# A change to a kernel

A Trainium2 kernel in Tile for eight cores. Each change is traced through the code before it is run; then its result is given, and at the end why.

## The inputs

From the reference program:

~~~python
D_MODEL = 2048
BATCH = 1
SEQ = 256
DEPTH = 2
HEAD_DIM = 128
GRID_W = 64
Q_BLOCK = 128
ROPE_THETA = 10000.0
EPS = 1e-6
A_HEADS = 4
A_KV_HEADS = 2
B_HEADS = 4
B_NOPE = 128
B_ROPE = 64
B_V = HEAD_DIM
B_Q_RANK = 384
B_KV_RANK = 256
C_HEADS = 4
C_KV_HEADS = 2
WINDOW = 128
D_HEADS = 4
D_HALF = HEAD_DIM // 2
N_BUCKETS = 32
MAX_DISTANCE = 128
N_BIAS_HEADS = C_HEADS + D_HEADS
D_FF = 4 * D_MODEL
N_MOD = 6
SPLIT_SIZES = (A_HEADS * HEAD_DIM, A_KV_HEADS * HEAD_DIM, A_KV_HEADS * HEAD_DIM,
               B_Q_RANK, B_KV_RANK, B_ROPE,
               C_HEADS * HEAD_DIM, C_KV_HEADS * HEAD_DIM, C_KV_HEADS * HEAD_DIM,
               D_HEADS * HEAD_DIM, D_HEADS * HEAD_DIM, D_HEADS * HEAD_DIM)
IN_COLS = sum(SPLIT_SIZES)
SPLIT_POINTS = tuple(int(v) for v in np.cumsum(SPLIT_SIZES)[:-1])
MIX_WIDTH = (A_HEADS + B_HEADS + C_HEADS + D_HEADS) * HEAD_DIM
kernel_name = 'hybrid_parallel_head_group_encoder'
_drawn_inputs = setup_float32
def setup_float32(seed: int = 0) -> dict:
    key = jax.random.key(0)
    ks = jax.random.split(key, 21)
    def nrm(k, shape, scale):
        return jax.random.normal(k, shape, jnp.float32) * scale
    def gain(k, shape):
        return 1.0 + 0.02 * jax.random.normal(k, shape, jnp.float32)
    return {
        'x': nrm(ks[0], (BATCH, SEQ, D_MODEL), 1.0),
        'c': nrm(ks[1], (BATCH, D_MODEL), 1.0),
        'w_ada': nrm(ks[2], (DEPTH, D_MODEL, N_MOD * D_MODEL), 0.5 * D_MODEL ** -0.5),
        'b_ada': nrm(ks[3], (DEPTH, N_MOD * D_MODEL), 0.02),
        'norm1': gain(ks[4], (DEPTH, D_MODEL)),
        'w_in': nrm(ks[5], (DEPTH, D_MODEL, IN_COLS), D_MODEL ** -0.5),
        'a_q_norm': gain(ks[6], (DEPTH, HEAD_DIM)),
        'a_k_norm': gain(ks[7], (DEPTH, HEAD_DIM)),
        'b_q_norm': gain(ks[8], (DEPTH, B_Q_RANK)),
        'b_kv_norm': gain(ks[9], (DEPTH, B_KV_RANK)),
        'b_w_uq': nrm(ks[10], (DEPTH, B_Q_RANK, B_HEADS * (B_NOPE + B_ROPE)), B_Q_RANK ** -0.5),
        'b_w_ukv': nrm(ks[11], (DEPTH, B_KV_RANK, B_HEADS * (B_NOPE + B_V)), B_KV_RANK ** -0.5),
        'c_sink': nrm(ks[12], (DEPTH, C_HEADS), 1.0),
        'd_lambda': nrm(ks[13], (DEPTH, 4, D_HALF), 0.1),
        'd_sub_norm': gain(ks[14], (DEPTH, HEAD_DIM)),
        'w_out': nrm(ks[15], (DEPTH, MIX_WIDTH, D_MODEL), MIX_WIDTH ** -0.5),
        'norm2': gain(ks[16], (DEPTH, D_MODEL)),
        'w_ff1': nrm(ks[17], (DEPTH, D_MODEL, D_FF), D_MODEL ** -0.5),
        'w_ff2': nrm(ks[18], (DEPTH, D_FF, D_MODEL), D_FF ** -0.5),
        'rel_bias': nrm(ks[19], (N_BUCKETS, N_BIAS_HEADS), 0.5),
        'final_norm': gain(ks[20], (D_MODEL,)),
    }
def setup_float32(seed=0):
    import zlib
    import numpy as np
    out = dict(_drawn_inputs(seed))
    spreads = {}
    factors = {'norm1': 8.0,
     'a_q_norm': 8.0,
     'a_k_norm': 8.0,
     'b_q_norm': 8.0,
     'b_kv_norm': 8.0,
     'b_w_uq': 2.945,
     'c_sink': 8.0,
     'd_lambda': 8.0,
     'd_sub_norm': 8.0,
     'norm2': 4.598,
     'final_norm': 2.866}
    for name, (base, spread) in spreads.items():
        noise = np.random.default_rng([zlib.crc32(name.encode()), seed]).standard_normal(out[name].shape)
        drawn = base * np.exp(spread * noise) if base else spread * noise
        out[name] = __import__('jax').numpy.asarray(drawn.astype(out[name].dtype))
    for name, factor in factors.items():
        out[name] = (out[name] * factor).astype(out[name].dtype)
    return out
def setup_inputs():
    return {k: jnp.asarray(v).astype(jnp.bfloat16) for k, v in setup_float32(0).items()}
~~~

## The kernel

This version passes the check below. Parts that the changes do not touch are left out, as marked.

~~~python
import math
import contextlib
import ml_dtypes
import numpy as np
import concourse.bass as bass
import concourse.tile as tile
from concourse import mybir
F32 = mybir.dt.float32
BF = mybir.dt.bfloat16
FH = mybir.dt.float16
FR = mybir.dt.float32r
AF = mybir.ActivationFunctionType
ALU = mybir.AluOpType
AX = mybir.AxisListType
ET = mybir.EngineType
MUL, ADD, SUB, MAX = ALU.mult, ALU.add, ALU.subtract, ALU.max
GROUPS = [list(range(8))]
RANK = ("core_a", "core_b", "hbm")
EPS = 1e-6
RING = 9
CH = (0, 320, 576, 704, 128, 448)
NEG = -1.0e30
def input_shard_spec():
    return {
        "x": (None, None, RANK),
        "w_out": (None, None, RANK),
        "w_ff1": (None, None, RANK),
        "w_ff2": (None, RANK, None),
    }
def _bucket(rel):
    starts = [0, 1, 2, 3, 4, 5, 6, 7, 8, 12, 16, 23, 32, 46, 64, 91]
    n = abs(rel)
    b = max(i for i, s in enumerate(starts) if n >= s)
    return b + (16 if rel > 0 else 0)
# ... lines 35 to 44 left out
    def ang(pos):
        a = pos.astype(np.float32)[:, None] * inv[None, :]
        return np.concatenate([a, a], 1).T
    axial = np.concatenate([ang(tok // 64), ang(tok % 64)], 0)
    seq = np.concatenate([ang(tok), ang(tok)], 0)
    rope = np.stack([np.stack([np.cos(a), np.sin(a)], 1) for a in (axial, seq)]).astype(np.float32)
# ... lines 51 to 56 left out
    return oh.astype(b16), mask.astype(b16), rope, np.concatenate([np.eye(128, dtype=np.float32), rot], 1)
def kernel(tc, ins, outs):
    nc = tc.nc
    V, S, T, G, SP = nc.vector, nc.scalar, nc.tensor, nc.gpsimd, nc.sync
# ... lines 61 to 64 left out
    rope_d = nc.inline_tensor(rope_np, name="ropetab")
    eye_d = nc.inline_tensor(eye_np, name="eyemat")
    scratch = nc.dram_tensor("bias_scratch", [2, 128, 512], BF)
# ... lines 68 to 73 left out
    sp_pid = SP.snap(SP.partition_id())
# ... lines 75 to 79 left out
    def column(base, b, c, d, ac, dd, top):
        v = base + (sp_type & 1) * b + (sp_type >> 1) * c + is_d * d + (sp_sub - sub_bd) * ac + sub_d * dd
        return nc.s_assert_within(SP.snap(v), 0, top, skip_runtime_bounds_check_because="the eight ranks' columns are fixed and all lie in w_in")
    win_cols = (
        (column(512, 896, 1728, -384, 128, 256, 3968), 320),
        (column(768, 512, 1728, 256, 128, 256, 4032), 256),
        (column(0, 1024, 1728, 1024, 256, 256, 4032), 256),
    )
    gp_pid = G.snap(G.partition_id())
    es = contextlib.ExitStack()
    with es:
# ... lines 91 to 105 left out
        xin = act.tile([128, 256], FR, name="f0")[:].bitcast(BF).rearrange("p (t f) -> p t f", t=2)
        SP.dma_start(out=xin, in_=ins["x"][0].rearrange("(t p) f -> p t f", p=128))
        eyerot = const.tile([128, 256], F32, name="eyerot")
        SP.dma_start(out=eyerot[:], in_=eye_d[:, :])
        identf, rotf = eyerot[:, 0:128], eyerot[:, 128:256]
        PC = const.tile([16, 128], BF, name="PC")
        S.dma_start(out=PC[:], in_=ins["c"][0].rearrange("(k p) -> k p", p=128))
        ssx = const.tile([128, 2], F32, name="ssx")
        junk = act.tile([128, 256], FR, name="f1")[:].bitcast(BF)[:, 0:256]
        for t in range(2):
            S.activation(junk, xin[:, t, :], AF.Square, accum_out=ssx[:, t:t + 1])
        PA = const.tile([32, 256], BF, name="PA")
        S.dma_start(out=PA[0:12, :], in_=ins["b_ada"].rearrange("l (m f) -> (l m) f", m=6)[:, bass.ds(ac_pid * 256, 256)])
        S.dma_start(out=PA[12:14, :], in_=ins["norm1"][:, bass.ds(ac_pid * 256, 256)])
        S.dma_start(out=PA[14:16, :], in_=ins["norm2"][:, bass.ds(ac_pid * 256, 256)])
        S.dma_start(out=PA[16:17, :], in_=ins["final_norm"].rearrange("(o f) -> o f", o=1)[:, bass.ds(ac_pid * 256, 256)])
        PB = const.tile([16, 128], BF, name="PB")
        rope = const.tile([128, 2, 256], F32, name="rope")
        dl = const.tile([128, 2, 4, 64], BF, name="dl")
        csk = const.tile([128, 2, 2], BF, name="csk")
        rb = const.tile([33, 2], BF, name="rb")
        ohb = act.tile([128, 256], FR, name="f2")[0:33].bitcast(BF)
        def late_loads(part):
            ld = lambda o, i: G.dma_start(out=o, in_=i)
            if part == 0:
                ld(ohb, oh_d[:, :])
                ld(rb[0:32, :], ins["rel_bias"][:, bass.ds((gp_pid & 3) * 2, 2)])
                ld(rb[32:33, :], mask_d[:, bass.ds((gp_pid & 3) * 2, 2)])
                ld(rope[:], rope_d[bass.ds((gp_pid >> 1) & 1, 1), :, :, :].rearrange("o p c t -> (o p) c t"))
                return
            ld(PB[0:2, :], ins["a_q_norm"][:, :])
            ld(PB[2:4, :], ins["a_k_norm"][:, :])
            ld(PB[4:10, :], ins["b_q_norm"].rearrange("l (k p) -> (l k) p", p=128))
            ld(PB[10:14, :], ins["b_kv_norm"].rearrange("l (k p) -> (l k) p", p=128))
            ld(PB[14:16, :], ins["d_sub_norm"][:, :])
            ld(dl[:].rearrange("p a b c -> p (a b c)"), ins["d_lambda"].rearrange("l a b -> (l a b)").partition_broadcast(128))
            for l in range(2):
                ld(csk[:, l, :], ins["c_sink"][l, bass.ds((gp_pid & 1) * 2, 2)].partition_broadcast(128))
        def behind(later, earlier):
            tc.add_manual_dep(later.ins, earlier.ins.name, mybir.DependencyInfo(mybir.DependencyClass.NoSync, mybir.DependencyReason.DATA), reason="order")
        hist = []
        gate = []
        def after(i, earlier, reason):
            tc.add_manual_dep(i.ins, earlier, mybir.DependencyInfo(mybir.DependencyClass.Sync, mybir.DependencyReason.DATA), reason=reason)
        def wdma(dst, src, size, limit=990):
            i = SP.dma_start(out=dst, in_=src)
            if gate:
                after(i, gate.pop(), "sent")
            total = size
            for e, n in reversed(hist):
                total += n
                if total > limit:
                    after(i, e.ins.name, "pace")
                    break
            hist.append((i, size))
            return i
        def pieces(n, first=3):
            a = 0
            while a < n:
                b = n if n - a < 2 * first else a + first
                yield slice(a, b), b - a
                a = b
# ... lines 168 to 175 left out
        def load_ada(l, m):
            t = ring.tile([128, 16, 256], BF, name="wslot")
            src = ins["w_ada"][l].rearrange("(k p) n -> p k n", p=128)
            for h, n in pieces(16, 8 if l == 0 and m < 2 else 3):
                wdma(t[:, h, :], src[:, h, bass.ds(sp_pid * 256 + m * 2048, 256)], 64 * n, 1600 if l == 0 and m < 2 else 990)
            adaT[l][m] = t
        def load_win(l):
            t = win_pool.tile([128, 16, 832], BF, name="win")
            uq = win_pool.tile([128, 3, 384], BF, name="uq")
            ukv = win_pool.tile([128, 2, 512], BF, name="ukv")
            wiT[l], uqT[l], ukvT[l] = t, uq, ukv
            src = ins["w_in"][l].rearrange("(k p) n -> p k n", p=128)
            dst = 0
            for i, (so, n) in enumerate(win_cols):
                for h, m in pieces(16, 3 if l else 5):
                    d = wdma(t[:, h, dst:dst + n], src[:, h, bass.ds(so, n)], n * m // 4, 990 if l else 1600)
                    if l == 0 and i == 1 and h.start == 0:
                        after(d, h_sent.ins.name, "sent")
                dst += n
            wdma(ukv[:], ins["b_w_ukv"][l].rearrange("(k p) n -> p k n", p=128)[:, :, bass.ds(sp_sub * 512, 512)], 256)
            wdma(uq[:], ins["b_w_uq"][l].rearrange("(k p) n -> p k n", p=128)[:, :, bass.ds(sp_sub * 384, 384)], 288)
        def rope_rows(l, later=None):
            uqrT[l] = win_pool.tile([128, 3, 128], BF, name="uqr")
            for h in range(2):
                i = G.tensor_copy(uqrT[l][:, :, h * 64:h * 64 + 64], uqT[l][:, :, h * 192 + 128:h * 192 + 192])
                if later is not None:
                    behind(i, later)
        def load_wout(l):
            t = ring.tile([128, 16, 256], BF, name="wslot")
            src = ins["w_out"][l].rearrange("(k p) n -> p k n", p=128)
            for h, n in pieces(16):
                wdma(t[:, h, :], src[:, h, :], 64 * n)
            woT[l] = t
        def load_ff1(l):
            src = ins["w_ff1"][l].rearrange("(k p) n -> p k n", p=128)
            for c in range(4):
                t = ring.tile([128, 16, 256], BF, name="wslot")
                for h, n in pieces(16):
                    wdma(t[:, h, :], src[:, h, c * 256:c * 256 + 256], 64 * n)
                f1T[l][c] = t
        def load_ff2(l, cs_):
            src = ins["w_ff2"][l].rearrange("(k p) n -> p k n", p=128)
            for c in cs_:
                t = ring.tile([128, 8, 512], BF, name="wslot")
                for h, n in pieces(8, 1):
                    wdma(t[:, h, :], src[:, h, c * 512:c * 512 + 512], 128 * n)
                f2T[l][c] = t
        onesf = const.tile([128, 128], F32, name="onesf")
        V.memset(onesf[:], 1.0)
        onesr = const.tile([128, 128], FR, name="onesr")
        V.memset(onesr[:].bitcast(F32), 1.0)
        epsc = const.tile([128, 1], F32, name="epsc")
        V.memset(epsc[:], EPS)
        summed, paired = [None], [None]
        def tok_sumsq(xt):
            sq = tmp.tile([128, 256], FR, name="sqa")[:].rearrange("p (a b) -> p a b", a=2)
            S.activation(sq, xt[:], AF.Square)
            ps = pp.tile([128, 2], F32, name="mp")
            for j in range(2):
                summed[0] = T.matmul(ps[:], lhsT=sq[:, j, :], rhs=onesr[:, 0:2], start=(j == 0), stop=(j == 1))
            return ps
        def put_pair(dst, ps):
            V.tensor_copy(dst[:, 0:1], ps[:, 0:1])
            paired[0] = V.tensor_tensor(dst[:, 1:2], ps[:, 0:1], dst[:, 0:1], SUB)
        def logms(src, dst):
            V.tensor_reduce(dst, src, axis=AX.XY, op=ADD)
            S.activation(dst, dst, AF.Ln, bias=epsc[:], scale=1.0 / 2048)
        def row_of(col, o, later=None):
            dg = tmp.tile([128, 128], F32, name="diag")
            d = V.tensor_scalar(dg[:], identf, col, None, MUL)
            ps = sp_.tile([128, 128], F32, name="sp")
            i = T.matmul(ps[:], lhsT=onesf[:], rhs=dg[:], start=True, stop=True)
            if later is not None:
                behind(i, later)
            V.tensor_copy(o, ps[:])
            return d
        st_all = const.tile([128, 8, 4], BF, name="st_all")
        st_pay = const.tile([128, 2, 2], BF, name="st_pay")
        V.tensor_copy(st_pay[:, :, 0], ssx[:])
        V.tensor_tensor(st_pay[:, :, 1], ssx[:], st_pay[:, :, 0], SUB)
        load_ada(0, 1)
        with tc.collective(replica_groups=GROUPS, shared_outs=[st_all[:]], sems=1) as cc:
            inc = cc.remote_dma_broadcast_einops(st_all[:], st_pay[:].rearrange("p a b -> p (a b)"), remote_sem=cc.sems[0], repeat="R p f -> S p R f")
            gate.append(cc.last_trigger.ins.name)
            late_loads(0)
            late_loads(1)
            cc.wait_inc(cc.sems[0], inc, acquire=[st_all[:]])
        load_ada(0, 0)
        ident = const.tile([128, 128], BF, name="ident")
        V.tensor_copy(ident[:], identf)
        identh = const.tile([128, 128], FH, name="identh")
        V.tensor_copy(identh[:], identf)
        identh2 = const.tile([128, 256], FH, name="identh2")
        V.tensor_copy(identh2[:], eyerot[:])
        pcT_ps = pp.tile([128, 16], BF, name="mp")
        T.transpose(pcT_ps[:], PC[:], ident[0:16, 0:16])
        cc_ = sm.tile([128, 16], F32, name="cc_")
        V.tensor_copy(cc_[:], pcT_ps[:])
        e = sm.tile([128, 16], F32, name="silu_e")
# ... lines 275 to 277 left out
        cs = const.tile([128, 16, 2], BF, name="cs")
        V.tensor_tensor(e[:], cc_[:], e[:], MUL)
        V.tensor_copy(cs[:, :, 0], e[:])
        V.tensor_tensor(cs[:, :, 1], e[:], cs[:, :, 0], SUB)
        xs = []
        for t in range(2):
            xt = xp.tile([128, 2, 128], F32, name=f"x{t}")
            pt_ = sp_.tile([128, 2, 128], BF, name="sp")
            for j in range(2):
                T.transpose(pt_[:, j, :], xin[:, t, j * 128:j * 128 + 128], ident[:])
            V.tensor_copy(xt[:], pt_[:])
            xs.append(xt)
        pac = const.tile([128, 2, 17], F32, name="pac")
        pac_ps = pp.tile([128, 2, 18], BF, name="mp")
# ... lines 292 to 294 left out
        identr = const.tile([128, 128], FR, name="identr")
        V.tensor_copy(identr[:], identf)
        rotr = const.tile([128, 128], FR, name="rotr")
        V.tensor_copy(rotr[:], rotf)
        dup = const.tile([64, 2, 2, 64], FR, name="dup")
        V.tensor_copy(dup[:, 0], eyerot[0:64, 0:64].unsqueeze(1).to_broadcast([64, 2, 64]))
        V.tensor_copy(dup[:, 1], eyerot[0:64, 128:192].unsqueeze(1).to_broadcast([64, 2, 64]))
        pays = [ex.tile([128, 260], FH, name=f"pay{t}") for t in range(2)]
        for t in range(2):
            V.memset(pays[t][:], 0.0)
        pad = sp_.tile([128, 2], F32, name="sp")
        for i in range(20):
            T.matmul(pad[:], lhsT=identh[:], rhs=identh2[:, 0:2], start=True, stop=True)
        mods = {(l, m): const.tile([128, 2], F32, name=f"mod{l}_{m}") for l in range(2) for m in range(6)}
        def ada(l, m, after=None):
            ps = pp.tile([128, 2, 2], F32, name="mp")
            w = adaT[l][m]
            for j in range(2):
                for k in range(16):
                    i = T.matmul(ps[:, j, :], lhsT=w[:, k, j * 128:j * 128 + 128], rhs=cs[:, k, :], start=(k == 0), stop=(k == 15))
                    if after is not None and j == 0 and k == 0:
                        behind(i, after)
            o = mods[l, m]
            V.tensor_reduce(o[:], ps[:], axis=AX.X, op=ADD)
            V.tensor_tensor(o[:], o[:], pac[:, :, l * 6 + m], ADD)
            return o
        def gain(l, m, ncol, after=None):
            s = ada(l, m, after)
            V.scalar_tensor_tensor(s[:], s[:], 1.0, pac[:, :, ncol], ADD, MUL)
            return s
        def send(cc, i, dst, src, **pat):
            inc = cc.remote_dma_broadcast_einops(dst, src if isinstance(src, bass.AP) else src[:], remote_sem=cc.sems[i], **pat)
            cc.wait_inc(cc.sems[i], inc, acquire=[dst])
        AG = dict(repeat="R p f -> S p R f")
        A2A = dict(rearrange="R p S f -> S p R f")
        def gbuf():
            return ex.tile([128, 2, 8, 260], FH, name="g")
        def norm_payload(t, xt, g, shift, later=None):
            pay = pays[t]
            ps = pp.tile([128, 2], F32, name="mp")
            sq = tmp.tile([128, 256], FR, name="sqa")[:].rearrange("p (a b) -> p a b", a=2)
            for j in range(2):
                S.activation(sq[:, j, :], xt[:, j, :], AF.Square)
                summed[0] = T.matmul(ps[:], lhsT=sq[:, j, :], rhs=onesr[:, 0:2], start=(j == 0), stop=(j == 1))
                if later is not None and j == 1:
                    behind(summed[0], later)
                V.scalar_tensor_tensor(pay[:, j * 129:j * 129 + 128], xt[:, j, :], g[:, j:j + 1], rs0[t][:], MUL, MUL)
                V.tensor_copy(pay[:, j * 129 + 128:j * 129 + 129], shift[:, j:j + 1])
            put_pair(pay[:, 258:260].bitcast(BF), ps)
            return pay
        def ratio(t, gt):
            c = sm.tile([128, 1], F32, name="lr")
            logms(gt[:, t, :, 258:260].bitcast(BF), c[:])
            S.activation(c[:], c[:], AF.Exp, bias=hl0[:, t:t + 1], scale=-0.5)
            return c
        def zmm(ps, gt, t, lhs, earlier=None):
            for k in range(16):
                o = (k % 2) * 129
                last = T.matmul(ps[:, 0:129], lhsT=lhs(k), rhs=gt[:, t, k // 2, o:o + 129], start=(k == 0), stop=(k == 15))
                if earlier is not None and k == 0:
                    behind(last, earlier)
            return last
        def zmm2(ps, gt, lhs):
            for k in range(16):
                o = (k % 2) * 129
                last = T.matmul(ps[:, 0:258].rearrange("p (a b) -> p a b", a=2), lhsT=lhs(k), rhs=gt[:, :, k // 2, o:o + 129], start=(k == 0), stop=(k == 15))
            return last
        class Proj:
            def __init__(self, l, gt):
                self.l, self.gt, self.last = l, gt, None
                self.rr = act.tile([128, 2, 128], F32, name="rr")
            def mm(self, c, t=None, rows=128, off=None, bank=None, earlier=None):
                w = wiT[self.l]
                pool, tag = bank or (zp, "z")
                ps = pool.tile([128, 512], F32, name=tag)[:]
                off = CH[c] if off is None else off
                lhs = lambda k: w[:, k, off:off + rows]
                self.last = zmm2(ps[0:rows], self.gt, lhs) if t is None else zmm(ps, self.gt, t, lhs, earlier)
                return ps
            def drain(self, ps, c, t, out_, eng="act", also=None):
                copy = S.copy if eng == "act" else V.tensor_copy
                n = out_.shape[0]
                ps, zb = ps[0:n], held["zb"][0:n, c:c + 1]
                if t is None:
                    src, rr = ps[:, 0:258].rearrange("p (a b) -> p a b", a=2)[:, :, 0:128], self.rr[0:n]
                    out_ = out_.rearrange("p (a b) -> p a b", a=2)
                else:
                    src, rr = ps[:, 0:128], self.rr[:, t, :]
                if self.l == 0:
# ... lines 384 to 389 left out
                z = tmp.tile([128, 256], F32, name="zt2")[0:n]
                zv = z.rearrange("p (a b) -> p a b", a=2) if t is None else z[:, 0:128]
                scaled = V.tensor_tensor(zv, src, rr, MUL)
                if also is not None:
                    V.tensor_scalar(also[0][:, t * 128:t * 128 + 128], zv, zb, also[1], ADD, MUL)
                if eng == "act":
                    S.activation(out_, zv, AF.Identity, bias=zb)
                else:
                    V.tensor_scalar(out_, zv, zb, None, ADD)
                return [scaled]
            def row(self, t):
                row_of(ratio(t, self.gt)[:], self.rr[:, t, :], self.last)
            def early(self, folded, paired):
                half = lambda c: held["z", c][:, 0:128]
                ps = [self.mm(c, 0) for c in range(2)]
                self.row(0)
                for c in range(2):
                    self.drain(ps[c], c, 0, half(c), eng="act" if c else "dve")
                self.drain(self.mm(2, 0, bank=(lp, "lg")), 2, 0, half(2), eng="act")
                for i in self.drain(self.mm(3, 0, bank=(lp, "lg"), earlier=folded), 3, 0, half(3), eng="act"):
                    behind(i, paired)
            def run(self, arm):
                def step(c, t=None, ps=None):
                    o = arm.sixth if c == 5 else held["z", c][:]
                    if t is not None:
                        o = o[:, t * 128:t * 128 + 128]
                    if ps is None:
                        ps = self.mm(c, t, *(arm.sixth_at if c == 5 else ()))
                    self.count += 1
                    self.drain(ps, c, t, o, "act" if self.count % 2 or c in arm.scaled else "dve", arm.scaled.get(c))
                    arm.after(c)
# ... lines 421 to 433 left out
        def hold():
            held.clear()
            for i in range(5):
                held["z", i] = act.tile([128, 256], FR, name=f"zc{i}")
            held["mods"] = pp.tile([128, 3, 2, 2], F32, name="mp")
            held["zb"] = act.tile([128, 8], F32, name="zb")
            held["v"] = act.tile([128, 2, 2, 128], FH, name="vtok")
            held["c"] = act.tile([128, 8], F32, name="cols")
        def fa(i, w=256):
            return act.tile([128, w], FR, name=f"f{i}")
        def hc(i):
            return held["c"][:, i:i + 1]
        def tr_tok(src, dst):
            ps = sp_.tile([128, 128], FH, name="sp")
            T.transpose(ps[:], src, identh[:])
            V.tensor_copy(dst, ps[:])
        def squares(srcs):
            sqs = []
            for i, s in enumerate(srcs):
                q = tmp.tile([128, 256], FR, name="sqa") if i < 2 else fa(9)
                S.activation(q[:], s, AF.Square)
                sqs.append(q)
            return sqs
        def norm_row(srcs, n):
            ps = sp_.tile([128, 256], F32, name="sp")
            sqs = squares(srcs)
            for i, q in enumerate(sqs):
                T.matmul(ps[:], lhsT=onesr[:], rhs=q[:], start=(i == 0), stop=(i == len(sqs) - 1))
            rn = tmp.tile([128, 256], F32, name="rn")
            S.activation(rn[:], ps[:], AF.Ln, bias=epsc[:], scale=1.0 / n)
            S.activation(rn[:], rn[:], AF.Exp, scale=-0.5)
            return rn
        def norm_col(srcs, n, post, c, bank=None):
            pool, tag = bank or (sp_, "sp")
            ps = pool.tile([128, 2, 2], F32, name=tag)
            sqs = squares(srcs)
            for t in range(2):
                for i, q in enumerate(sqs):
                    T.matmul(ps[:, t, :], lhsT=q[:, t * 128:t * 128 + 128], rhs=onesr[:, 0:2], start=(i == 0), stop=(i == len(sqs) - 1))
            S.activation(c, ps[:, :, 0], AF.Ln, bias=epsc[:], scale=1.0 / n)
            S.activation(c, c, AF.Exp, scale=-0.5)
            V.tensor_scalar(c, c, post, None, MUL)
        def rope_mix(src, cos, rmat, full=None):
            ps = sp_.tile([128, 256], F32, name="sp")
            T.matmul(ps[:], lhsT=rmat, rhs=src, start=True, stop=True)
            a = tmp.tile([128, 256], F32, name="ra")
            b = tmp.tile([128, 256], F32, name="rb_")
            V.tensor_tensor(a[:], src if full is None else full, cos, MUL)
            V.tensor_tensor(b[:], ps[:], rope[:, 1, :], MUL)
            return a, b
        def softmax(lgs, scales, sink=None, mult=1.0):
            n = len(lgs)
            mx = sm.tile([128, 2 * n], F32, name=f"mx{n}")
            nm = sm.tile([128, 2 * n], F32, name=f"nm{n}")
            su = sm.tile([128, 2 * n], F32, name=f"su{n}")
            ps = []
            for i, lg in enumerate(lgs):
# ... lines 491 to 499 left out
                p = tmp.tile([128, 2, 256], FH, name=f"p{i}")
# ... lines 501 to 504 left out
            if sink is not None:
                e_ = sm.tile([128, 2], F32, name="es")
# ... lines 507 to 511 left out
        def pv(ps, su, v, banks, where):
            n = len(ps)
            pool, tag = banks
            tp = [pool.tile([128, 512], F32, name=tag)[:, 0:256] for _ in range(2)]
            dg = {}
            for k in range(2 * n):
                dg[k] = tmp.tile([128, 128], FH, name=f"dg{k}")
# ... lines 519 to 523 left out
            pt = tmp.tile([128, 2, 256], FH, name="pt")
# ... lines 525 to 527 left out
            o = pool.tile([128, 512], F32, name=tag)
# ... lines 529 to 532 left out
        BANKS = (((sp_, "sp"), (pp, "op")), ((zp, "z"), (lp, "lg")))
        class Arm:
            def __init__(self, l, proj, po):
                self.l, self.po, self.proj = l, po, proj
                self.v = held["v"]
                self.z = [held["z", c] for c in range(5)]
                self.setup()
                proj.run(self)
                self.project()
            def vrow(self, t, j, src):
                vt = tmp.tile([128, 128], FH, name="vt")
                V.tensor_copy(vt[:], src)
                tr_tok(vt[:], self.v[:, t, j, :])
            whole = halves = (0, 2, 3, 1)
            scaled = {}
            def after(self, c):
                pass
            def setup(self):
                pass
            def late(self):
                pass
            def put(self, j, o):
                V.tensor_copy(self.po[:, :, j * 128:j * 128 + 128], o[:, 0:256].rearrange("p (a b) -> p a b", a=2))
            def mods(self):
                for i, m in enumerate((2, 3, 4)):
                    for j in range(2):
                        for k in range(16):
                            mm = T.matmul(held["mods"][:, i, j, :], lhsT=adaT[self.l][m][:, k, j * 128:j * 128 + 128], rhs=cs[:, k, :], start=(k == 0), stop=(k == 15))
                            if i == j == k == 0:
                                behind(mm, self.scored)
            def attend(self):
                lgs = [lp.tile([128, 512], F32, name="lg")[:].rearrange("p (a b) -> p a b", a=2) for j in range(2)]
                for j in range(2):
                    self.scores(j, lgs[j])
                self.late()
                sms = [softmax([lgs[j]], self.scales(j), self.sink(j), self.mult) for j in range(2)]
                self.mods()
                for j in range(2):
                    self.put(j, pv(*sms[j], lambda kb: self.vtok(j, kb), *BANKS[j]))
            mult = 1.0
            def scales(self, j):
                return None
            def sink(self, j):
                return None
            def vtok(self, j, kb):
                return self.v[:, kb, j, :]
        class ArmA(Arm):
            def setup(self):
                l = self.l
                self.gc, self.gr = [], []
                for i, col in enumerate((l, 2 + l)):
                    gc = fa(i)
                    V.tensor_scalar(gc[:], rope[:, 0, :], pbc[:, col:col + 1], None, MUL)
                    gr = act.tile([128, 128], FR, name=f"gr{i}")
                    V.tensor_scalar(gr[:], rotf, pbc[:, col:col + 1], None, MUL)
                    self.gc.append(gc)
                    self.gr.append(gr)
                self.k = fa(2)
# ... lines 591 to 606 left out
            def scores(self, j, lg):
                for qb in range(2):
                    self.scored = T.matmul(lg[:, qb, :], lhsT=self.q[j][:, qb * 128:qb * 128 + 128], rhs=self.k[:], start=True, stop=True)
            def scales(self, j):
                return held["c"][:, 2 * j:2 * j + 2]
            def vtok(self, j, kb):
                return self.v[:, kb, 0, :]
        def scale_bias(l, mult):
            if l == 0:
                for j in range(2):
                    V.tensor_scalar(biasr[j][:], bias[j][:], mult, None, MUL)
        class ArmC(Arm):
            mult = 128 ** -0.5
            def project(self):
                for t in range(2):
                    self.vrow(t, 0, self.z[1][:, t * 128:t * 128 + 128])
            def scores(self, j, lg):
                if j == 0:
                    scale_bias(self.l, 128 ** 0.5)
                T.matmul(lg.rearrange("p a b -> p (a b)"), lhsT=identr[:], rhs=biasr[j][:].rearrange("p a b -> p (a b)"), start=True, stop=False)
                for qb in range(2):
                    self.scored = T.matmul(lg[:, qb, :], lhsT=self.z[2 + j][:, qb * 128:qb * 128 + 128], rhs=self.z[0][:], start=False, stop=(qb == 1))
            def sink(self, j):
                return sinkf[:, self.l, j:j + 1]
            def vtok(self, j, kb):
                return self.v[:, kb, 0, :]
        class ArmD(Arm):
            whole, halves, sixth_at = (0, 4, 1, 5, 2, 3), (0, 1, 4, 5, 2, 3), (128, 448)
            def setup(self):
                l = self.l
                self.sixth = fa(4)[:]
                self.nlam, self.sg = hc(4), hc(5)
                V.tensor_scalar(self.nlam, lam[:, l:l + 1], -1.0, None, MUL)
                V.tensor_scalar(self.sg, pbc[:, 14 + l:15 + l], 1.0 - lam_init[l], None, MUL)
                self.q = [self.z[0], self.z[4]]
                self.k = [self.z[1], self.sixth]
                self.sms = []
                scale_bias(self.l, 8.0)
            def after(self, c):
                if c == (4 if self.l else 5):
                    self.score(0)
                if c == 2:
                    self.score(1)
                if c in (2, 3):
                    for t in range(2):
                        self.vrow(t, c - 2, self.z[c][:, t * 128:t * 128 + 128])
            def project(self):
                pass
            def score(self, j):
                lgs = [pool.tile([128, 512], F32, name=tag)[:].rearrange("p (a b) -> p a b", a=2) for pool, tag in ([(lp, "lg")] * 2 if j == 0 else [(pp, "op"), (sp_, "sp")])]
                for lg in lgs:
                    T.matmul(lg.rearrange("p a b -> p (a b)"), lhsT=identr[:], rhs=biasr[j][:].rearrange("p a b -> p (a b)"), start=True, stop=False)
                for qb in range(2):
                    for i, lg in enumerate(lgs):
                        h = slice(i * 64, i * 64 + 64)
                        self.scored = T.matmul(lg[:, qb, :], lhsT=self.q[j][h, qb * 128:qb * 128 + 128], rhs=self.k[j][h, :], start=False, stop=(qb == 1))
                ps, su = softmax(lgs, None, None, 0.125)
                V.tensor_scalar(su[:, 2:4], su[:, 2:4], self.nlam, None, MUL)
                self.sms.append((ps, su))
            def attend(self):
                sms = self.sms
                self.mods()
                os_ = [pv(*sms[j], lambda kb: self.v[:, kb, j, :], *(((zp, "z"), (lp, "lg")), ((zp, "z"), (lp, "lg")))[j]) for j in range(2)]
                for j in range(2):
                    o = os_[j][:, 0:256]
                    rn = norm_row([o], 128)
                    V.scalar_tensor_tensor(self.po[:, :, j * 128:j * 128 + 128], o.rearrange("p (a b) -> p a b", a=2), self.sg, rn[:].rearrange("p (a b) -> p a b", a=2), MUL, MUL)
        class ArmB(Arm):
            whole, halves, sixth_at = (0, 4, 5, 1, 2, 3), (1, 2, 3, 0, 4, 5), (64, 256)
            def setup(self):
                l = self.l
                self.sixth = fa(4)[0:64]
                self.lat = [act.tile([128, 256], FH, name=f"lat{c}") for c in range(5)]
                self.scaled = {}
                for i, c in enumerate((2, 3, 1)):
                    g = pbc[:, 4 + 3 * l + i:5 + 3 * l + i]
                    self.scaled[c] = self.lat[i][:], g
                    if l:
                        V.tensor_scalar(self.lat[i][:, 0:128], self.z[c][:, 0:128], g, None, MUL)
                self.kr = fa(2)
                self.kn = [fa(0), fa(1)]
            def project(self):
# ... lines 689 to 694 left out
                bank = lambda: sp_.tile([128, 256], F32, name="sp")
# ... lines 696 to 698 left out
                rn = tmp.tile([128, 256], F32, name="rn")
                S.activation(rn[:], ps[:], AF.Ln, bias=epsc[:], scale=1.0 / 256)
                S.activation(rn[:], rn[:], AF.Exp, scale=-0.5)
                kz = pp.tile([128, 512], F32, name="op")
                for i in range(2):
                    T.matmul(kz[:, i * 256:i * 256 + 256], lhsT=dup[:, i, :, :].rearrange("p a b -> p (a b)"), rhs=krz, start=True, stop=True)
                a = [tmp.tile([128, 256], F32, name="ra") for _ in range(2)]
                b = [tmp.tile([128, 256], F32, name="rb_") for _ in range(2)]
# ... lines 707 to 721 left out
                qz_ = lp.tile([128, 512], F32, name="lg")
# ... lines 723 to 732 left out
            def late(self):
                l = self.l
                ukv, lat = ukvT[l], self.lat
                lf = [self.z[2][:], self.z[3][:], self.z[1][:]]
                norm_col(lf, 384, 192 ** -0.5, held["c"][:, 0:2], (zp, "z"))
                for t in range(2):
                    ps = zp.tile([128, 512], F32, name="z")[:, 0:256]
                    for k in range(2):
                        T.matmul(ps.rearrange("p (a b) -> p a b", a=2), lhsT=lat[3 + k][:, t * 128:t * 128 + 128], rhs=ukv[:, k, :].rearrange("p (h c) -> p h c", h=2)[:, :, 128:256], start=(k == 0), stop=(k == 1))
                    S.copy(self.v[:, t, :, :].rearrange("p a b -> p (a b)"), ps)
            def scores(self, j, lg):
                for qb in range(2):
                    c = slice(qb * 128, qb * 128 + 128)
                    T.matmul(lg[:, qb, :], lhsT=self.qn[j][:, c], rhs=self.kn[j][:], start=True, stop=False)
                    self.scored = T.matmul(lg[:, qb, :], lhsT=qz[j][:, c], rhs=self.kr[:], start=False, stop=True)
            def scales(self, j):
                return held["c"][:, 0:2]
        def warm(n, rhs, later=None):
            ps = sp_.tile([128, 512], F32, name="sp")
            for i in range(n):
                mm = T.matmul(ps[:].rearrange("p (a b) -> p a b", a=2), lhsT=identh[:], rhs=rhs.unsqueeze(1).to_broadcast([128, 2, 256]), start=True, stop=True)
                if later is not None and i == 0:
                    behind(mm, later)
        lm0 = const.tile([128, 2], F32, name="lm0")
        r0 = sm.tile([128, 2], F32, name="r0")
# ... lines 758 to 761 left out
        hl0 = const.tile([128, 2], F32, name="hl0")
        S.mul(hl0[:], lm0[:], 0.5)
        rs0 = [const.tile([128, 128], F32, name=f"rs0_{t}") for t in range(2)]
        rps = sp_.tile([128, 2, 128], F32, name="sp")
        for t in range(2):
            dg = tmp.tile([128, 128], F32, name="diag")
# ... lines 768 to 770 left out
        for t in range(2):
            h = tmp.tile([128, 256], F32, name="ra")[:].rearrange("p (a b) -> p a b", a=2)
            V.tensor_tensor(h, xs[t][:], rps[:, t, :].unsqueeze(1).to_broadcast([128, 2, 128]), MUL)
            hs.append(h)
        bias = [const.tile([128, 2, 256], BF, name=f"bias{h}") for h in range(2)]
        biasr = [const.tile([128, 2, 256], FR, name=f"biasr{h}") for h in range(2)]
        bss = []
        rbb = const.tile([33, 2, 128], BF, name="rbb")
        V.tensor_copy(rbb[:], rb[:].unsqueeze(2).to_broadcast([33, 2, 128]))
        for h in range(2):
            bp = lp.tile([128, 512], F32, name="lg")
            T.matmul(bp[:], lhsT=rbb[:, h, :], rhs=ohb, start=True, stop=True)
            bs = tmp.tile([128, 2, 256], FH, name="pt")[:].rearrange("p a b -> p (a b)").bitcast(BF)
            S.copy(bs, bp[:])
            bss.append(bs)
        g1 = gain(0, 1, 12)
        sh1 = ada(0, 0)
        gts = gbuf()
        with tc.collective(replica_groups=GROUPS, shared_outs=[gts[:]], sems=2) as cc:
            for t in range(2):
                pay = pays[t]
                V.tensor_scalar(pay[:, 0:128], hs[t][:, 0, :], g1[:, 0:1], sh1[:, 0:1], MUL, ADD)
                S.activation(pay[:, 129:257], hs[t][:, 1, :], AF.Identity, scale=g1[:, 1:2], bias=sh1[:, 1:2])
                send(cc, t, gts[:, t], pay, **AG)
            h_sent = cc.last_trigger
        load_win(0)
        for t in range(2):
            S.copy(rs0[t][:], rps[:, t, :])
        for h in range(2):
            G.dma_start(out=scratch[h], in_=bss[h])
        for h in range(2):
            for qb in range(2):
                a = scratch[h]
                src = bass.AP(tensor=a.tensor, offset=h * 65536 + 255 - 128 * qb, ap=[[511, 128], [1, 256]])
                G.dma_start(out=bias[h][:, qb, :], in_=src)
        pbT_ps = pp.tile([128, 16], BF, name="mp")
        T.transpose(pbT_ps[:], PB[:], ident[0:16, 0:16])
        pbc = const.tile([128, 16], F32, name="pbc")
        V.tensor_copy(pbc[:], pbT_ps[:])
        warm(6, pays[1][:, 0:256])
        lam = const.tile([128, 2], F32, name="lam")
        lam_init = [0.8 - 0.6 * math.exp(-0.3 * l) for l in range(2)]
        for l in range(2):
            pr = sm.tile([128, 2, 64], F32, name="lamp")
            V.tensor_tensor(pr[:, 0, :], dl[:, l, 0, :], dl[:, l, 1, :], MUL)
            V.tensor_tensor(pr[:, 1, :], dl[:, l, 2, :], dl[:, l, 3, :], MUL)
            ls = sm.tile([128, 2], F32, name="lams")
            V.tensor_reduce(ls[:], pr[:], axis=AX.X, op=ADD)
            S.activation(ls[:], ls[:], AF.Exp)
            V.tensor_tensor(lam[:, l:l + 1], ls[:, 0:1], ls[:, 1:2], SUB)
            V.tensor_scalar(lam[:, l:l + 1], lam[:, l:l + 1], lam_init[l], None, ADD)
        sinkf = const.tile([128, 2, 2], F32, name="sinkf")
        V.tensor_copy(sinkf[:], csk[:])
        qz = [const.tile([128, 256], FR, name=f"qz{j}") for j in range(2)]
# ... lines 825 to 828 left out
        for l in range(2):
# ... lines 830 to 834 left out
            po = act.tile([128, 2, 256], FH, name="po")
            hold()
            proj = Proj(l, gts)
            if l:
                proj.early(folded[0], paired[0])
            for arm in tc.Switch(idx, 4):
                (ArmA, ArmB, ArmC, ArmD)[arm](l, proj, po).attend()
                warm(((16, 12, 14, 13), (34, 10, 32, 12))[l][arm], identh2[:], self_last[0])
            ots = [ex.tile([128, 8, 256], FH, name=f"o{t}") for t in range(2)]
            gt2 = gbuf()
            with tc.collective(replica_groups=GROUPS, shared_outs=[b[:] for b in ots] + [gt2[:]], sems=4) as cc:
                send(cc, 0, ots[0][:], po[:, 0], **AG)
                send(cc, 1, ots[1][:], po[:, 1], **AG)
                gate.append(cc.last_trigger.ins.name)
                if l == 0:
# ... lines 850 to 853 left out
                m3 = act.tile([128, 3, 2], F32, name="m3")
# ... lines 855 to 859 left out
                for t in range(2):
                    ps = [zp.tile([128, 512], F32, name="z") if t == 0 else lp.tile([128, 512], F32, name="lg") for _ in range(2)]
                    x2 = xp.tile([128, 2, 128], F32, name=f"x{t}")
# ... lines 863 to 874 left out
            us = act.tile([128, 8, 2, 128], FH, name="u")
            ub = act.tile([128, 8], F32, name="ub")
            rf = act.tile([128, 2, 128], F32, name="rf")
            rowed = [None]
            def ff1(c, t=None):
                ps = zp.tile([128, 512], F32, name="z")
# ... lines 881 to 888 left out
                z = tmp.tile([128, 256], F32, name="ra")
                r = tmp.tile([128, 256], F32, name="rb_")
                if t is None:
                    src, rr, u = ps[:, 0:258].rearrange("p (a b) -> p a b", a=2)[:, :, 0:128], rf[:], us[:, c]
                    z, r = (v[:].rearrange("p (a b) -> p a b", a=2) for v in (z, r))
                else:
                    src, rr, u, z, r = ps[:, 0:128], rf[:, t, :], us[:, c, t, :], z[:, 0:128], r[:, 0:128]
                V.tensor_tensor(z, src, rr, MUL)
# ... lines 897 to 906 left out
            ys = [ex.tile([128, 8, 256], FH, name=f"y{t}") for t in range(2)]
            rcs = [ex.tile([128, 8, 256], FH, name=f"o{t}") for t in range(2)]
            gts = gbuf()
            xn = [None, None]
            def ff2(t, q, after_fold=None):
                ps = zp.tile([128, 512], F32, name="z")
                for i in range(4):
                    c = q * 4 + i
                    for k in range(8):
                        mm = T.matmul(ps[:, i * 128:i * 128 + 128], lhsT=f2T[l][q][:, k, i * 128:i * 128 + 128], rhs=us[:, k, t, :], start=(k == 0), stop=(k == 7))
                        done[0] = mm
                        if after_fold is not None and i == k == 0:
                            behind(mm, after_fold)
                dst = ys[t][:, 2 * q:2 * q + 2, :].rearrange("p a b -> p (a b)")
                if q % 2:
                    S.copy(dst, ps[:])
                else:
                    V.tensor_copy(dst, ps[:])
            folded, done = [None], [None]
            def fold(t):
                x2 = xp.tile([128, 2, 128], F32, name=f"x{t}")
                ps = pp.tile([128, 512], F32, name="op")
# ... lines 929 to 933 left out
                if l == 0:
                    return norm_payload(t, x2, g1, sh1)
                pay = pays[t]
                ss = tok_sumsq(x2)
                ps = sp_.tile([128, 2, 128], FH, name="sp")
                for j in range(2):
                    xg = tmp.tile([128, 128], FH, name="xg")
                    V.scalar_tensor_tensor(xg[:], x2[:, j, :], pac[:, j, 16:17], rs0[t][:], MUL, MUL)
                    T.transpose(ps[:, j, :], xg[:], identh[:])
                V.tensor_copy(pay[:, 0:256], ps[:].rearrange("p a b -> p (a b)"))
                put_pair(pay[:, 258:260].bitcast(BF), ss)
                return pay
            with tc.collective(replica_groups=GROUPS, shared_outs=[b[:] for b in rcs] + [gts[:]], sems=4) as cc:
                for q in range(4):
                    ff2(0, q)
                send(cc, 0, rcs[0][:], ys[0], **A2A)
                for q in range(2):
                    ff2(1, q)
# ... lines 952 to 956 left out
                if l == 0:
                    send(cc, 2, gts[:, 0], pay0, **AG)
                ff2(1, 3, summed[0])
                send(cc, 1, rcs[1][:], ys[1], **A2A)
                if l == 1:
                    send(cc, 2, gts[:, 0], pay0, **AG)
                    warm(8, identh2[:], done[0])
                send(cc, 3, gts[:, 1], fold(1), **AG)
                g_sent = cc.last_trigger
                if l == 0:
                    gate.append(g_sent.ins.name)
            xs = xn
            if l == 0:
                rope_rows(1, g_sent)
        for t in range(2):
            c = ratio(t, gts)
            ob = ex.tile([128, 8, 256], FH, name=f"y{t}")[:].bitcast(BF)
# ... lines 974 to 980 left out
~~~

## The check

Each version is built for the chip and then run in the instruction-level simulator with its race detector on. The run must end, and the outputs must be finite and agree with the reference within bounds. A version can fail by a data race, a semaphore race, a deadlock, NaN or inf, wrong values, a read of memory that it has not written, or a refusal by the build. The simulator fills memory that was never written with NaN and refuses most reads of bytes that still belong to an earlier tile. Tile gives a tile its slot at its first write; tiles of one tag take their slots in the order in which the code first writes them, while other ready work may be reordered; a deadlock over slots is found when the kernel is built. The race detector takes semaphore waits and drains, with what follows from them, as order. Queue order serves between TensorE's matmuls and transposes, except in the row-tile case below; on another engine it does not order a compute instruction's write after an earlier compute instruction's read, whatever the distance. It also counts as data races, when nothing orders them, two engines on one PSUM bank and 32-partition quadrant, reads included; two matmuls from different row tiles of one tiling mode into one bank and quadrant; and two Pool instructions in which different Q7 cores both read or both write the same 16 partitions, the cores being counted from each operand's start partition. A wait on an engine's compute instruction covers its earlier compute instructions. Most reads of SBUF or PSUM bytes last written under another tensor's name are refused, padding included.

## Change 1, to the kernel above

~~~diff
--- before.py
+++ after.py
@@ -131,7 +131,6 @@
                 ld(ohb, oh_d[:, :])
                 ld(rb[0:32, :], ins["rel_bias"][:, bass.ds((gp_pid & 3) * 2, 2)])
                 ld(rb[32:33, :], mask_d[:, bass.ds((gp_pid & 3) * 2, 2)])
-                ld(rope[:], rope_d[bass.ds((gp_pid >> 1) & 1, 1), :, :, :].rearrange("o p c t -> (o p) c t"))
                 return
             ld(PB[0:2, :], ins["a_q_norm"][:, :])
             ld(PB[2:4, :], ins["a_k_norm"][:, :])
@@ -176,8 +175,8 @@
         def load_ada(l, m):
             t = ring.tile([128, 16, 256], BF, name="wslot")
             src = ins["w_ada"][l].rearrange("(k p) n -> p k n", p=128)
-            for h, n in pieces(16, 8 if l == 0 and m < 2 else 3):
-                wdma(t[:, h, :], src[:, h, bass.ds(sp_pid * 256 + m * 2048, 256)], 64 * n, 1600 if l == 0 and m < 2 else 990)
+            for h, n in pieces(16, 4 if l == 0 and m < 2 else 3):
+                wdma(t[:, h, :], src[:, h, bass.ds(sp_pid * 256 + m * 2048, 256)], 64 * n, 1100 if l == 0 and m < 2 else 990)
             adaT[l][m] = t
         def load_win(l):
             t = win_pool.tile([128, 16, 832], BF, name="win")
@@ -234,9 +233,8 @@
             for j in range(2):
                 summed[0] = T.matmul(ps[:], lhsT=sq[:, j, :], rhs=onesr[:, 0:2], start=(j == 0), stop=(j == 1))
             return ps
-        def put_pair(dst, ps):
-            V.tensor_copy(dst[:, 0:1], ps[:, 0:1])
-            paired[0] = V.tensor_tensor(dst[:, 1:2], ps[:, 0:1], dst[:, 0:1], SUB)
+        def put_sum(dst, ps):
+            paired[0] = V.tensor_copy(dst, ps[:, 0:1])
         def logms(src, dst):
             V.tensor_reduce(dst, src, axis=AX.XY, op=ADD)
             S.activation(dst, dst, AF.Ln, bias=epsc[:], scale=1.0 / 2048)
@@ -256,7 +254,6 @@
         load_ada(0, 1)
         with tc.collective(replica_groups=GROUPS, shared_outs=[st_all[:]], sems=1) as cc:
             inc = cc.remote_dma_broadcast_einops(st_all[:], st_pay[:].rearrange("p a b -> p (a b)"), remote_sem=cc.sems[0], repeat="R p f -> S p R f")
-            gate.append(cc.last_trigger.ins.name)
             late_loads(0)
             late_loads(1)
             cc.wait_inc(cc.sems[0], inc, acquire=[st_all[:]])
@@ -340,11 +337,11 @@
                     behind(summed[0], later)
                 V.scalar_tensor_tensor(pay[:, j * 129:j * 129 + 128], xt[:, j, :], g[:, j:j + 1], rs0[t][:], MUL, MUL)
                 V.tensor_copy(pay[:, j * 129 + 128:j * 129 + 129], shift[:, j:j + 1])
-            put_pair(pay[:, 258:260].bitcast(BF), ps)
+            put_sum(pay[:, 258:260].bitcast(F32), ps)
             return pay
         def ratio(t, gt):
             c = sm.tile([128, 1], F32, name="lr")
-            logms(gt[:, t, :, 258:260].bitcast(BF), c[:])
+            logms(gt[:, t, :, 258:260].bitcast(F32), c[:])
             S.activation(c[:], c[:], AF.Exp, bias=hl0[:, t:t + 1], scale=-0.5)
             return c
         def zmm(ps, gt, t, lhs, earlier=None):
@@ -793,6 +790,7 @@
                 S.activation(pay[:, 129:257], hs[t][:, 1, :], AF.Identity, scale=g1[:, 1:2], bias=sh1[:, 1:2])
                 send(cc, t, gts[:, t], pay, **AG)
             h_sent = cc.last_trigger
+            G.dma_start(out=rope[:], in_=rope_d[bass.ds((gp_pid >> 1) & 1, 1), :, :, :].rearrange("o p c t -> (o p) c t"))
         load_win(0)
         for t in range(2):
             S.copy(rs0[t][:], rps[:, t, :])
@@ -941,7 +939,7 @@
                     V.scalar_tensor_tensor(xg[:], x2[:, j, :], pac[:, j, 16:17], rs0[t][:], MUL, MUL)
                     T.transpose(ps[:, j, :], xg[:], identh[:])
                 V.tensor_copy(pay[:, 0:256], ps[:].rearrange("p a b -> p (a b)"))
-                put_pair(pay[:, 258:260].bitcast(BF), ss)
+                put_sum(pay[:, 258:260].bitcast(F32), ss)
                 return pay
             with tc.collective(replica_groups=GROUPS, shared_outs=[b[:] for b in rcs] + [gts[:]], sems=4) as cc:
                 for q in range(4):
~~~

### Trace

1. The hunks in the diff's order.
- `late_loads(0)` loses the `rope` load.
- `load_ada` uses `pieces(16, 4)` and limit 1100 for layer 0, m < 2, where it used 8 and 1600. This touches `ring` tag `wslot` and `hist`.
- `put_pair` becomes `put_sum`: one copy of `ps[:, 0:1]` into `dst`, with `paired[0]` set to that copy.
- The first collective no longer appends its trigger to `gate`.
- `norm_payload` and `ratio` view columns 258:260 as F32, where they were two BF values. This touches `pays[t]`, `gts` and `gt2`.
- The second collective gains `G.dma_start(out=rope[:], ...)` after `h_sent`.
- `fold`, layer 1, calls `put_sum` with the F32 view.

2. The rope load. Does any read come before the new write? The tile is made by `rope = const.tile([128, 2, 256], F32, name="rope")`, and the only writer is now the load in the second collective. The printed readers are `V.tensor_scalar(gc[:], rope[:, 0, :], ...)` in `ArmA.setup` and `rope[:, 1, :]` in `rope_mix`. Both run under `tc.Switch`, which the code writes after the second collective on every rank. The load is outside the switch, so no arm skips it. The write precedes the reads in trace order, and the dependency is a tile access with a DMA semaphore wait. The 990-odd lines between them hold no printed rope reader.

3. Legality of that DMA. Source and destination are both F32, so there is no cast. Its source row is `bass.ds((gp_pid >> 1) & 1, 1)`, the same register expression as before, defined by `gp_pid = G.snap(...)` above. It is traced inside a collective after both `send` calls, and `h_sent = cc.last_trigger` is read one line earlier, so it does not alter the trigger that `load_win` waits on. Could it form a cycle with the collective? It waits on nothing from `load_win`, and no send waits on rope. Its Pool neighbours are the sends' triggers and the later `G.dma_start(out=scratch[h], ...)`; these touch other bytes. It closes.

4. `pieces(16, 4)` by hand. a=0: 16 < 8 is false, giving 0:4. a=4: 12 is not below 8, giving 4:8. a=8: 8 < 8 is false, giving 8:12. a=12: 4 < 8, giving 12:16. Four pieces of 4 cover all 16 rows, each of size 256. For `load_ada(0, 1)` the totals at the four pieces are 256, 512, 768 and 1024, none above 1100, so no pacing edge. In `load_ada(0, 0)` the first piece counts 256, 512, 768, 1024, 1280: the edge goes to the first piece of `load_ada(0, 1)`, an earlier DMA. Each later piece waits in the same way on the one four back.

5. `load_win(0)` first trip: size 320·5//4 = 400, limit 1600. Counting back gives 656, 912, 1168, 1424, 1680, so the edge goes to the fifth piece back. Every edge points backwards on the SP queue, so pacing cannot close a cycle. The `h_sent` edge is unchanged: it hangs on the first piece of the second column group, and `g1` and `sh1` need the two ada tiles issued earlier on that queue.

6. The removed `gate.append`. `wdma` does `if gate: after(i, gate.pop(), "sent")`. Before, the first piece of `load_ada(0, 0)` waited for the statistics trigger. Did that edge protect bytes? The DMA writes a fresh `wslot` tile, the second of nine, while the trigger concerns `st_pay` and `st_all`. Nothing is shared, so only timing was lost. The next appends and pops remain paired.

7. `put_sum` addresses. `pays[t]` is `[128, 260]` FH; column 258 lies at byte 516, a multiple of 4, and two FH elements make one F32, so `dst` is `[128, 1]`. The source `ps[:, 0:1]` is F32 in PSUM, a single PSUM input, legal for VectorE. The copy writes exactly the four bytes which the pair wrote. `paired[0]` is still a Vector instruction, as `behind(i, paired)` needs.

8. `ratio`. `gt` is `[128, 2, 8, 260]` FH; the view `[128, 8, 2]` becomes `[128, 8, 1]` F32, with a step of 130 and offset t·1040 + 129, all whole. `tensor_reduce` over XY adds eight sums instead of sixteen halves, in F32. The magnitude is the same and the precision better. The layer-0 gather carries zeros there from `V.memset(pays[t][:], 0.0)`; layer 0's row path is in left-out `drain` and `run` lines, on which no verdict is placed. `st_pay` keeps its BF pair, so `st_all` is consistent.

9. Left-out callers of `put_pair`: some lines of the second half-layer are not printed, so a remaining call cannot be checked; the two printed callers are both changed. No printed line still names `put_pair`.

10. What do the four bytes look like while they travel? `send` passes `pay` whole, so the broadcast moves `src[:]` as 260 FH elements into `gts`/`gt2`, also FH. Before, each half was a BF value: a sum of squares near some hundreds is about 0x43xx, and its remainder about 0x3Fxx or 0xBFxx. As FH patterns these are finite, since a non-finite FH needs 0x7Cxx to 0x7Fxx or 0xFCxx to 0xFFxx, which as BF would be some 1e36 or larger. Now the low half is the lower 16 mantissa bits of an F32 sum, practically arbitrary.

11. How often is that non-finite as FH? Five exponent bits all ones is one pattern in 32. A payload has 128 partitions, two token tiles and eight ranks, so 2048 sums per gather and about 64 such halves. With four F32-carrying rounds or fewer, some appear on practically any schedule, unless the sums have few mantissa bits, which FR squares summed over 256 columns do not.

12. Does anything compute on those bytes as FH? `zmm` and `zmm2` read `o:o + 129` with o = 0 or 129, columns 0 to 257. No printed matmul or Vector line reads 258:260 as FH. `ratio` reads them as F32, where the value is the intact sum. So as bytes the numbers are right, and a byte-moving DMA keeps them. The Trainium skill describes a plain DMA as a copy and does not say whether element patterns are inspected.

13. The remaining question is the check itself, which fails a version when NaN or inf turns up on the way. The broadcast's operand is typed FH, and about 64 of its elements in each gather are NaN or inf patterns in that type. The pair form, which cost an extra subtraction on the Vector engine, had the property that no such pattern could arise. Whether the simulator looks at the DMA's elements is not settled by a printed line.

14. Weighing. Rope, pacing and gate close. Addresses and arithmetic of the F32 sum close. The one open matter is the F32 word travelling as two FH elements, certain to include non-finite patterns if those are looked at, first in the payload made by `norm_payload` in the middle of layer 0. If they are not looked at, the version gives right values. The forecast leans narrowly to the non-finite report.

Verdict before the run: it produces NaN or inf (chance of passing: 46 in 100).

### Result

The version produced NaN or inf.

~~~text
concourse.bass_interp.WorkerFailure: Worker process crashed during simulation: 2 (exit code 1), 5 (exit code 1), 8 (exit code 1)
Worker 2 raised bass_rust.NonfiniteError: pay0_240 has 4 nan elements, 0.01201923076923077%
(The other workers' errors are in this exception's `raised`, and on stderr.)
~~~

## Trying a fix

Steps 10 to 13 found it: the 4 nan elements in `pay0_240` are 4 of 128·260 FH elements, 0.01202%, low halves of F32 sums. A repair must send halves finite as FH; the BF pair does so, in `put_sum`, both callers and `ratio`.

~~~diff
--- before.py
+++ after.py
@@ -235,5 +235,6 @@
             return ps
         def put_sum(dst, ps):
-            paired[0] = V.tensor_copy(dst, ps[:, 0:1])
+            V.tensor_copy(dst[:, 0:1], ps[:, 0:1])
+            paired[0] = V.tensor_tensor(dst[:, 1:2], ps[:, 0:1], dst[:, 0:1], SUB)
         def logms(src, dst):
             V.tensor_reduce(dst, src, axis=AX.XY, op=ADD)
@@ -338,9 +339,9 @@
                 V.scalar_tensor_tensor(pay[:, j * 129:j * 129 + 128], xt[:, j, :], g[:, j:j + 1], rs0[t][:], MUL, MUL)
                 V.tensor_copy(pay[:, j * 129 + 128:j * 129 + 129], shift[:, j:j + 1])
-            put_sum(pay[:, 258:260].bitcast(F32), ps)
+            put_sum(pay[:, 258:260].bitcast(BF), ps)
             return pay
         def ratio(t, gt):
             c = sm.tile([128, 1], F32, name="lr")
-            logms(gt[:, t, :, 258:260].bitcast(F32), c[:])
+            logms(gt[:, t, :, 258:260].bitcast(BF), c[:])
             S.activation(c[:], c[:], AF.Exp, bias=hl0[:, t:t + 1], scale=-0.5)
             return c
@@ -940,5 +941,5 @@
                     T.transpose(ps[:, j, :], xg[:], identh[:])
                 V.tensor_copy(pay[:, 0:256], ps[:].rearrange("p a b -> p (a b)"))
-                put_sum(pay[:, 258:260].bitcast(F32), ss)
+                put_sum(pay[:, 258:260].bitcast(BF), ss)
                 return pay
             with tc.collective(replica_groups=GROUPS, shared_outs=[b[:] for b in rcs] + [gts[:]], sems=4) as cc:
~~~

A rounded BF sum and its BF remainder have FH exponents below all ones at these magnitudes, so neither payload can carry NaN or inf patterns, and `ratio` adds the same pair again. No tile or semaphore is added. The moved `rope` load, the four pieces with limit 1100 and the dropped `gate` entry stay; a race in them, hidden by the early stop, is the remaining risk, and a small one. Chance of passing: 93 in 100.

The patched version passed the check.

The run confirms that the version passes with the BF pair restored, and with the moved `rope` load, four-piece pacing and dropped `gate` entry kept. No hunk was tested alone, and the patched version was not run on a chip. The patch only quiets the check: the F32 word was intact. It gives up that word and the single copy. "A repair must send halves finite as FH" is too strong: a payload declared F32 was not tried.

## Why change 1 failed

The deciding rule comes from the message: its percentage counts the whole payload in FH elements, so the F32 word is judged as two FH numbers and not as the value that `ratio` reads. It does not tell the tile's declared type from the type of the broadcast's operand, since both are FH. BF bits read as non-finite FH only from about 2.7e36 upward, and that protected the passing kernel.

On a chip only the checker objects: the broadcast is typed FH on both sides, so no cast applies, the Trainium skill describes the default DMA operation as a memory copy, and only `ratio` reads those columns, as F32 (not run).

The trace in hindsight. Steps 10 and 11 decided it; step 10 holds, and so does the one pattern in 32 of step 11. The pacing totals (1280, 1680), the offset 129 and step 130, and 2048/32 = 64 all recount correctly.

Step 2 is false where it says "The 990-odd lines between them hold no printed rope reader". The hunk headers put the old load near 131 and the new one near 790, some 660 lines. Those lines hold the text of `rope_mix` and `ArmA.setup`, which only execute later.

Step 11 is false where it gives "a payload" two token tiles and eight ranks, and step 13 where it gives the broadcast's operand about 64 such elements. One payload is one token tile on one rank, with 128 sums and so about 128/32 = 4 such halves, the number in the message; 64 is the count over both tiles and all eight ranks.

Step 13 left open whether element patterns are inspected; the message settles that they are. Step 8 rested partly on left-out lines. Step 9 left open a remaining call of `put_pair`; the patched version defines no `put_pair` and passed, so none is executed. The message names no instruction, and the choice of `norm_payload` in layer 0 stays likely.

To carry over. When a change packs an F32 value through a bitcast into a 16-bit float tile, work out what each half reads as in the 16-bit type in which the tile is declared and sent. A checker that judges that type can report NaN even though the word is intact.
